# Two-layer stack of four recurrent mixers and a routed expert layer

A Trainium2 kernel in raw Bass, and a series of changes to it. Each change is traced through the code, then its result is given.

Activations stay on chip in `arena`, which is cut into 101 pages of 512 columns that different stages reuse under different names. The sync engine streams 212 weight blocks per layer through a four-slot ring, and the Tensor engine multiplies them into PSUM banks that Activation and Vector empty. Each layer normalises its input, runs four recurrent mixers, projects the result back into `XT`, and then runs a router with 128 expert blocks. No scheduler orders the engines: every dependency between engines is a semaphore, and the `Tally` class keeps running counts so that `done` waits for an engine's own instruction and `take` waits for the next signal of another engine. A `take` that is left out or added therefore shifts the value of every later `take` of that semaphore on that engine, until the code sets that count anew.

## The inputs

The reference program's inputs, by name, type and shape:

~~~text
x: float32 [1, 512, 1024]
norm_mix: float32 [2, 1024]
norm_ffn: float32 [2, 1024]
norm_final: float32 [1024]
w_in: float32 [2, 1024, 6680]
w_out: float32 [2, 2048, 1024]
gdn_conv_w: float32 [2, 4, 1536]
gdn_a_log: float32 [2, 4]
gdn_dt_bias: float32 [2, 4]
gdn_norm: float32 [2, 128]
hgrn_lb_logits: float32 [2, 512]
hgrn_norm: float32 [2, 128]
lru_conv_w: float32 [2, 4, 512]
lru_conv_b: float32 [2, 512]
lru_w_a: float32 [2, 4, 128, 128]
lru_b_a: float32 [2, 512]
lru_w_x: float32 [2, 4, 128, 128]
lru_b_x: float32 [2, 512]
lru_lambda: float32 [2, 512]
gla_w_gate: float32 [2, 16, 256]
gla_b_gate: float32 [2, 256]
gla_norm: float32 [2, 128]
peer_w_q: float32 [2, 1024, 2048]
peer_sub_keys: float32 [2, 8, 2, 128, 128]
peer_u: float32 [2, 16384, 1024]
peer_v: float32 [2, 16384, 1024]
~~~

## The kernel

This version passes the check below. Parts that the changes do not touch are left out, as marked.

~~~python
from contextlib import ExitStack
import numpy as np
import concourse.bass as bass
from concourse import mybir
F32 = mybir.dt.float32
BF16 = mybir.dt.bfloat16
U16 = mybir.dt.uint16
U32 = mybir.dt.uint32
ALU = mybir.AluOpType
ACT = mybir.ActivationFunctionType
AX = mybir.AxisListType
P = 128
T = 512
D = 1024
L = 2
KC = D // P
C = P
NC = T // C
NH = 4
NM = 2 * D // P
EPS = 1e-6
PH, NK, TK = 8, 128, 16
LEVELS = [1 << n for n in range(7)]
BIG = -3.0e38
LN_FLOOR = 2.0 ** -63
XT, HT, RING, YT = 0, 8, 16, 24
NPAGES = 101
RING_SLOTS = 4
C_IN, C_X, C_R, C_I, C_A, SMALL = 89, 67, 71, 75, 79, 83
A_IN, A_Q, A_K, A_V, A_ROWG, A_ROWB, A_EXPG = 40, 53, 57, 61, 65, 66, 67
A_DEC, A_ATT, A_X, A_XT, A_MS, A_R, A_P, A_KD, A_BV, A_S, A_VN = 71, 75, 40, 44, 48, 52, 67, 79, 83, 87, 88
LB_K, L_B, L_E, L_QS, L_KS, L_ATT, L_KD, L_O, L_S = 40, 44, 48, 53, 57, 61, 67, 71, 66
B_Q, B_F, B_V = 89, 93, 97
D_Q, D_K, D_F, D_V = 75, 79, 83, 85
R_Q, R_SK, R_SC, R_TMP, R_CAND, R_EQ, R_SM, R_SEL = 24, 40, 44, 48, 49, 53, 57, 61
V_BUF, GELU, IJW, G_BUF = 24, 32, 34, 37
OH_B, OH_A = 24, 28
CHUNK_I = 64
GRP = 4
PC = {}
_at = 0
for _name, _n in (("norm_mix", 8), ("norm_ffn", 8), ("conv_a", 48), ("gdn_norm", 1), ("hgrn_norm", 1), ("gla_norm", 1),
                  ("conv_c", 16), ("conv_cb", 4), ("b_a", 4), ("b_x", 4), ("lam", 4), ("gla_b", 2), ("lb", 8),
                  ("a_log", 1), ("dt", 1), ("norm_final", 8)):
    PC[_name] = (_at, _n)
    _at += _n
NPC = _at
N_IN = 44 + 8
N_STREAM = N_IN + 16 + 16 + NK
class Tally:
    def __init__(self, eng):
        self.eng, self.put, self.got = eng, {}, {}
    def tell(self, ins, sem):
        ins.then_inc(sem, 1)
        self.put[sem] = self.put.get(sem, 0) + 1
    def done(self, ins, sem):
        self.tell(ins, sem)
        self.eng.wait_ge(sem, self.put[sem])
    def take(self, sem, n=1):
        self.got[sem] = self.got.get(sem, 0) + n
        self.eng.wait_ge(sem, self.got[sem])
def build_program(nc, x, wstream, pcol, small, wgate, skeys, vexp, const_f, const_m, out):
    with ExitStack() as ctx:
        def sb(name, shape, dt=F32):
            return ctx.enter_context(nc.sbuf_tensor(name, shape, dt))
        sems = {}
        def sem(name):
            sems[name] = ctx.enter_context(nc.semaphore(name))
            return sems[name]
        arena = sb("arena", [P, NPAGES * T])
        cf = sb("cf", [P, 2 * P])
# ... lines 72 to 76 left out
        ps = ctx.enter_context(nc.psum_tensor("ps", [P, 8, T], F32))
        def pg(a, n=1):
            return arena[:, a * T:(a + n) * T]
        def pg3(a, n, w=T):
            return arena[:, a * T:a * T + n * w].rearrange("p (n t) -> p n t", t=w)
        def par(name, k=0, n=1):
            o = PC[name][0] + k
            return pc[:, o:o + n]
        ident = cf[:, 0:P]
        iota = cf[:, P:2 * P]
        m_ge = cm[:, 7 * P:8 * P]
        def m_level(n):
            return cm[:, n * P:(n + 1) * P]
        eps_c, lamc, lbc, lb1, tmpc = cols[:, 0:1], cols[:, 1:5], cols[:, 5:9], cols[:, 9:13], cols[:, 13:17]
        alog_e, one_c = cols[:, 17:18], cols[:, 18:19]
# ... lines 92 to 97 left out
        x_ready, sq_ready, norm_sum, norm_root, h_ready = map(sem, ("x_ready", "sq_ready", "norm_sum", "norm_root", "h_ready"))
        block_done, evac_done = sem("block_done"), sem("evac_done")
        par_act, par_dve, ones_ready = sem("par_act"), sem("par_dve"), sem("ones_ready")
        tm_done, tm_evac = sem("tm_done"), sem("tm_evac")
        xc_ready, cgate_done, cgate_evac, loga_ready, cexp_ready, cm_ready, csqrt_ready, c_done = map(
            sem, ("xc_ready", "cgate_done", "cgate_evac", "loga_ready", "cexp_ready", "cm_ready", "csqrt_ready", "c_done"))
        aconv_ready, silu_ready, rows_raw, rows_done = map(sem, ("aconv_ready", "silu_ready", "rows_raw", "rows_done"))
        asq_ready, asum_done, aroot_ready, qk_ready = map(sem, ("asq_ready", "asum_done", "aroot_ready", "qk_ready"))
        sp_in, sp_ln = sem("sp_in"), sem("sp_ln")
        bc_done, bc_used, expg_ready, col_done, dec_in, dec_exp, dec_ready = map(
            sem, ("bc_done", "bc_used", "expg_ready", "col_done", "dec_in", "dec_exp", "dec_ready"))
        prod_done, prod_used, tr_done, tr_used = map(sem, ("prod_done", "prod_used", "tr_done", "tr_used"))
        amat_ready, lev_masked, lev_p, lev_pc, lev_d, lev_x = map(sem, ("amat_ready", "lev_masked", "lev_p", "lev_pc", "lev_d", "lev_x"))
# ... lines 111 to 128 left out
        def slot(s, w=P):
            return arena[:, (RING + 2 * s) * T:(RING + 2 * s + 2) * T].rearrange("p (k m) -> p k m", m=w)
# ... lines 131 to 133 left out
        def _(sp):
            t = Tally(sp)
            sp.dma_start(pg(XT, KC), x).then_inc(x_loaded, 16)
            sp.dma_start(cf[:, :], const_f).then_inc(c_loaded, 16)
            sp.dma_start(cm[:, :], const_m).then_inc(c_loaded, 16)
            for l in range(L):
                if l:
# ... lines 141 to 145 left out
                for n in range(N_IN + 32):
                    k = base + n
                    if k >= RING_SLOTS:
                        sp.wait_ge(block_done, k - RING_SLOTS + 1)
                    sp.dma_start(arena[:, (RING + 2 * (n % 4)) * T:(RING + 2 * (n % 4) + 2) * T], wstream[k]).then_inc(ring_loaded[n % 4], 16)
                    if n == N_IN + 16:
# ... lines 152 to 154 left out
                for ch in range(NK // CHUNK_I):
                    with sp.Fori(0, g_chunk) as g:
                        for s in range(GRP):
                            sp.wait_ge(block_done, g * GRP + (k0 + ch * CHUNK_I + s - RING_SLOTS + 1))
                            sp.dma_start(arena[:, (RING + 2 * s) * T:(RING + 2 * s + 2) * T],
                                         wstream[bass.ds(g * GRP + (k0 + ch * CHUNK_I + s), 1)].rearrange("a p n -> p (a n)")
# ... lines 161 to 168 left out
        JOBS = 45 + 16
        @block.tensor
        def _(pe):
# ... lines 172 to 174 left out
            def norm():
                t.take(sq_ready, 2)
                for k in range(KC):
                    ins = pe.matmul(ps[:, 7, :], ones[:, :], pg(YT + k), start=k == 0, stop=k == KC - 1)
                t.tell(ins, norm_sum)
                t.take(h_ready)
            def bank():
                if jobs[0] >= 2:
                    t.take(evac_done)
                jobs[0] += 1
                return (jobs[0] - 1) % 2
            def next_slot():
                s = nblk[0] % RING_SLOTS
                pe.wait_ge(ring_loaded[s], 16 * (nblk[0] // RING_SLOTS + 1))
                nblk[0] += 1
                return s
            def project(n):
                for _ in range(n):
                    b, s = bank(), next_slot()
                    for k in range(KC):
                        ins = pe.matmul(ps[:, b, :], slot(s)[:, k, :], hT[:, k, :], start=k == 0, stop=k == KC - 1)
                    ins.then_inc(block_done, 1)
            def project_small():
                b = bank()
                sw = arena[:, SMALL * T:SMALL * T + 768].rearrange("p (k m) -> p k m", m=96)
                for k in range(KC):
                    ins = pe.matmul(ps[0:96, b, :], sw[:, k, :], hT[:, k, :], start=k == 0, stop=k == KC - 1)
                t.tell(ins, rows_raw)
            def project_tokens():
                for q in range(4):
                    s = next_slot()
                    for k in range(2):
                        for c in range(NC):
                            ins = pe.matmul(ps[:, 2 + c, :], hT[:, 2 * q + k, c * C:(c + 1) * C], slot(s, T)[:, k, :],
                                            start=q == 0 and k == 0, stop=q == 3 and k == 1)
                    ins.then_inc(block_done, 1)
                t.take(tm_evac)
            def group_c():
                sw = arena[:, SMALL * T + 768:SMALL * T + 1792].rearrange("p (g m) -> p g m", m=P)
                for g in range(4):
                    t.take(xc_ready)
                    if g:
                        t.take(cgate_evac)
                    pe.matmul(ps[:, 6, :], sw[:, g, :], pg(C_X + g), start=True, stop=True)
                    t.tell(pe.matmul(ps[:, 7, :], sw[:, 4 + g, :], pg(C_X + g), start=True, stop=True), cgate_done)
                t.take(cgate_evac)
            def level_systems(b):
                return [(b, c) for c in range(NC)]
            def transposes(src, use):
                for b in range(NH):
                    for c in range(NC):
                        ins = pe.transpose(ps[:, 2 + b, c * C:(c + 1) * C], src[:, b, c * C:(c + 1) * C], ident)
                    t.tell(ins, tr_done)
                t.take(tr_used, 4)
            def group_a():
# ... lines 230 to 277 left out
                S, VN, R, ATT, KD = pg3(A_S, NH, C), pg3(A_VN, NH, C), pg3(A_R, NH, C), pg3(A_ATT, NH), pg3(A_KD, NH)
# ... lines 279 to 298 left out
            def head_norm():
                for h in range(NH):
                    t.take(osq_ready)
                    t.tell(pe.matmul(ps[:, 2 + h, :], ones[:, :], pg(L_E + h), start=True, stop=True), osum_done)
                t.take(oroot_ready, 4)
            def gate_d():
                for m in range(2):
                    ins = pe.matmul(ps[:, 2 + m, :], wg[64:80, m * P:(m + 1) * P], lowrank, start=True, stop=True)
                t.tell(ins, dgate_done)
            def linear(qa, ka, va):
                qT, kT, QS, KS = pg3(qa, NH), pg3(ka, NH), pg3(L_QS, NH), pg3(L_KS, NH)
                ATT, KD, S, V = pg3(L_ATT, NH), pg3(L_KD, NH), pg3(L_S, NH, C), pg3(va, NC)
                t.take(la_ready)
                for n in range(8):
                    a, b = (kT, qT) if n == 0 else (KS, QS)
                    if n:
                        t.take(la_q)
                        t.take(la_k)
                    for h in range(NH):
                        if n:
                            t.take(la_used)
                        for c in range(NC):
                            q = slice(c * C, (c + 1) * C)
                            ins = pe.matmul(ps[:, 2 + h, q], a[:, h, q], b[:, h, q], start=True, stop=True)
                        t.tell(ins, la_att)
                t.take(la_used, 4)
                t.take(la_q)
                t.take(la_k)
                transposes(KS, None)
                t.take(s_ready)
                for c in range(NC):
                    q = slice(c * C, (c + 1) * C)
                    for h in range(NH):
                        pe.matmul(ps[:, 4, h * C:(h + 1) * C], S[:, h, :], QS[:, h, q], start=True, stop=False)
                        ins = pe.matmul(ps[:, 4, h * C:(h + 1) * C], V[:, c, h * C:(h + 1) * C], ATT[:, h, q], start=False, stop=True)
                    t.tell(ins, o_done)
                    for h in range(NH):
                        ins = pe.matmul(ps[:, 5, h * C:(h + 1) * C], KD[:, h, q], V[:, c, h * C:(h + 1) * C], start=True, stop=True)
                    t.tell(ins, s_done)
                    t.take(s_ready)
                    t.take(o_used)
            def out_projection():
                t.take(y_ready, 4)
                for m in range(8):
                    if m >= 2:
                        t.take(op_used)
                    for half in range(2):
                        s = next_slot()
                        for k in range(8):
                            ins = pe.matmul(ps[:, 6 + m % 2, :], slot(s)[:, k, :], yT[:, 8 * half + k, :],
                                            start=half == 0 and k == 0, stop=half == 1 and k == 7)
                        ins.then_inc(block_done, 1)
                t.take(op_used, 2)
            def router(l):
# ... lines 353 to 371 left out
            def build_gates(l, ch):
                base = (l * 2 + ch) * (T // 8)
                hb, ha = pg3(OH_B, 16, P), pg3(OH_A, 16, CHUNK_I)
                with pe.Fori(0, T // 16) as i:
                    for half in range(2):
                        pe.wait_ge(hot_ready, i * 2 + (base + half + 1))
                        pe.wait_ge(gate_stored, i * 2 + (base + half + 1))
                        for k in range(8):
                            ins = pe.matmul(ps[:, half, k * CHUNK_I:(k + 1) * CHUNK_I], hb[:, 8 * half + k, :], ha[:, 8 * half + k, :], start=True, stop=True)
                        ins.then_inc(outer_done, 1)
            def experts(l, ch):
                g0 = l * n_grp + ch * g_chunk
                pe.wait_ge(gate_stored, (l * 2 + ch + 1) * (T // 8) + 2)
                with pe.Fori(0, g_chunk) as g:
                    for b in range(GRP):
                        pe.wait_ge(ring_loaded[b], g * 16 + 16 * ((N_STREAM * l + N_IN + 32) // 4 + ch * g_chunk + 1))
                        pe.wait_ge(gelu_ready, g * GRP + (g0 * GRP + b + 1))
                        for k in range(KC):
                            ins = pe.matmul(ps[:, b % 2, :], slot(b)[:, k, :], hT[:, k, :], start=k == 0, stop=k == KC - 1)
                        ins.then_inc(block_done, 1)
                    pe.wait_ge(v_loaded, g * 16 + 16 * (g0 + 1))
                    for m in range(8):
# ... lines 394 to 403 left out
            for k in range(3):
                pe.matmul(ps[:, 6, 0:P], ones[:, :], ones[:, :], start=True, stop=True).then_inc(mix_done if k == 2 else outer_done, 1)
            for l in range(L):
                norm()
# ... lines 408 to 433 left out
        def _(act):
            t = Tally(act)
            def f(out_, in_, func, sem_=None, **kw):
                t.done(act.activation(out_, in_, func, **kw), sem_ or act_step)
            def norm(l, first, scale=1.0 / D):
                if first and l == 0:
                    act.wait_ge(x_loaded, 16)
                elif first:
                    act.wait_ge(acc_done, 4 + l * n_grp * 8)
                else:
                    t.take(x_ready)
                for k in range(2):
                    f(pg(YT + 4 * k, 4), pg(XT + 4 * k, 4), ACT.Square, sq_ready)
                t.take(norm_sum)
                f(pg(YT + 8), ps[:, 7, :], ACT.Sqrt, norm_root, scale=scale, bias=eps_c)
            jobs = [0]
            def evacs(n, write):
                for m in range(n):
                    t.take(block_done)
                    write(m, ps[:, jobs[0] % 2, :])
                    jobs[0] += 1
            def softplus_tail(z, tmp, sig_):
                f(tmp, z, ACT.Abs)
                f(tmp, tmp, ACT.Exp, scale=-1.0)
                f(tmp, tmp, ACT.Ln, sig_, bias=1.0)
            def params(l):
                act.wait_ge(p_loaded, 32 * (l + 1))
                f(alog_e[0:4], par("a_log")[0:4], ACT.Exp)
                softplus_tail(par("lam", 0, 4), tmpc, par_act)
                t.take(par_dve)
                f(lbt[:, 0:8], lbt[:, 0:8], ACT.Exp, par_act)
            def tokens(dst):
                t.take(block_done, 4)
                f(pg(dst, 4), ps[:, 2:6, :], ACT.Copy, tm_evac)
            def store(dst):
                return lambda m, src: f(pg(dst + m), src, ACT.Copy, evac_done)
            def head_norm(o):
                for h in range(NH):
                    f(pg(L_E + h), pg(o + h), ACT.Square, osq_ready)
                for h in range(NH):
                    t.take(osum_done)
                    f(pg(L_QS + h), ps[:, 2 + h, :], ACT.Sqrt, oroot_ready, scale=1.0 / P, bias=eps_c)
            def recurrence(o, delta):
                for c in range(NC):
                    q = slice(c * C, (c + 1) * C)
                    if delta:
                        t.take(vn_done)
                        f(pg(A_VN), ps[:, 3, :], ACT.Copy, vn_ready)
                    t.take(o_done)
                    f(pg3(o, NH)[:, :, q], ps[:, 4, :].rearrange("p (h t) -> p h t", h=NH), ACT.Copy, o_used)
            def linear(f_page, k_page, b_page, n_level_signals):
                for n in range(1, 9):
                    t.take(la_diff)
                    f(pg(L_E, 4), pg(L_E, 4), ACT.Abs)
                    if n == 8:
                        f(pg(L_B, 4), pg(L_B, 4), ACT.Exp)
                    f(pg(L_E, 4), pg(L_E, 4), ACT.Exp, la_e, scale=-1.0)
                for h in range(NH):
                    t.take(tr_done)
                    f(pg(L_KD + h), ps[:, 2 + h, :], ACT.Copy, tr_used)
                recurrence(L_O, False)
                head_norm(L_O)
            t.take(ones_ready)
            for k in range(4):
                f(ps[:, k % 2, k:k + 1], ones[:, 0:1], ACT.Copy, gate_stored if k < 2 else gelu_ready)
            for l in range(L):
                norm(l, True)
# ... lines 501 to 510 left out
                row_g, row_b, row_t = (arena[0:4, a * T:(a + 1) * T] for a in (A_ROWG, A_ROWB, A_S))
                f(row_g, src[0:4], ACT.Identity, bias=par("dt")[0:4])
                f(lowrank, src[64:80], ACT.Copy)
                f(row_b, src[32:36], ACT.Sigmoid, evac_done)
# ... lines 515 to 524 left out
                t.take(c_done)
                for m in range(12):
                    t.take(aconv_ready)
                    f(pg(A_Q + m), pg(A_Q + m), ACT.Silu)
                    t.take(block_done)
                    src = ps[:, jobs[0] % 2, :]
                    jobs[0] += 1
                    if m < 4:
                        f(pg(B_Q + m), src, ACT.Silu, evac_done)
                    elif m < 8:
                        f(pg(YT + m), src, ACT.Silu, evac_done)
                    else:
                        f(pg(B_F + m - 8), src, ACT.Copy, evac_done)
                tokens(B_V)
                for m in range(8):
                    f(pg(A_X + m), pg(A_Q + m), ACT.Square, asq_ready)
                for m in range(8):
                    t.take(asum_done)
                    if m == 4:
                        t.take(qk_ready)
                    f(pg(A_MS + m % 4), ps[:, 6 + m % 2, :], ACT.Sqrt, aroot_ready, bias=eps_c)
                t.take(qk_ready)
                t.take(bc_done)
                f(pg(A_EXPG, 4), ps[:, 2:6, :], ACT.Exp, expg_ready)
                t.take(dec_in)
                f(pg(A_DEC, 4), pg(A_DEC, 4), ACT.Exp)
                f(cols[:, 52:84], cols[:, 52:84], ACT.Exp, dec_exp)
                for dst, scale in ((A_KD, kdc), (A_BV, bct)):
                    for h in range(NH):
                        t.take(tr_done)
                        for c in range(NC):
                            col = scale[:, h * NC + c:h * NC + c + 1] if dst == A_KD else scale[:, c * NH + h:c * NH + h + 1]
                            f(pg3(dst, NH)[:, h, c * C:(c + 1) * C], ps[:, 2 + h, c * C:(c + 1) * C], ACT.Copy,
                              tr_used if c == NC - 1 else None, scale=col)
                t.take(bc_done)
                for n in range(7):
                    for b in range(NH):
                        t.take(lev_p)
                        f(pg(A_P + b), ps[:, 2 + b, :], ACT.Copy, lev_pc)
                recurrence(A_V, True)
                head_norm(A_V)
                t.take(dk_clear)
                for m in range(2):
                    t.take(block_done)
                    src = ps[:, jobs[0] % 2, :]
                    jobs[0] += 1
                    f(pg(D_Q + 2 * m), src, ACT.Copy, scale=64 ** -0.5)
                    f(pg(D_Q + 2 * m + 1), src, ACT.Copy, evac_done, scale=64 ** -0.5)
                for m in range(2):
                    t.take(block_done)
                    src = ps[:, jobs[0] % 2, :]
                    jobs[0] += 1
                    f(pg(D_K + 2 * m)[0:64], src[0:64], ACT.Copy)
                    f(pg(D_K + 2 * m + 1)[64:128], src[64:128], ACT.Copy, evac_done)
                evacs(4, lambda m, src: f(pg(YT + 12 + m), src, ACT.Silu, evac_done))
                tokens(D_V)
                t.take(sp_in)
                softplus_tail(pg(D_F, 2), pg(L_E, 2), sp_ln)
                f(pg(LB_K, 4), pg(B_F, 4), ACT.Sigmoid, scale=-1.0)
                f(pg(B_F, 4), pg(B_F, 4), ACT.Sigmoid, la_sig)
                t.take(la_lnin)
                f(pg(B_F, 4), pg(B_F, 4), ACT.Ln, la_ln)
                linear(B_F, LB_K, L_B, 9)
                linear(D_F, D_K, L_B, 9)
                norm(l, False)
                t.got[block_done] += 16
                evacs(16, store(R_Q))
                def scores(tile):
                    t.take(sc_done)
                    if tile:
                        t.take(sc_used)
                    f(pg(R_SC, 4), ps[:, 2:6, :], ACT.Copy, sc_evac)
                scores(0)
                for tile in range(NC):
                    if tile + 1 < NC:
                        scores(tile + 1)
                    t.take(best_ready)
                    best = pg(R_SM + 3)[:, 0:P]
                    f(best, best, ACT.Exp, best_exp)
                t.take(sc_used)
                for tile in range(NC):
                    t.take(selt_done)
                    f(pg3(IJW, 3)[:, :, tile * C:(tile + 1) * C], ps[:, 6, 0:3 * P].rearrange("p (k t) -> p k t", k=3), ACT.Copy, selt_evac)
                for ch in range(NK // CHUNK_I):
                    base = (l * 2 + ch) * (T // 8)
                    if ch:
                        act.wait_ge(mix_done, (l * n_grp + ch * g_chunk) * 8 + 1)
                    with act.Fori(0, T // 16) as i:
                        for half in range(2):
                            act.wait_ge(outer_done, i * 2 + (base + half + 3))
                            act.activation(gates[:, :, bass.ds(i * 16 + 8 * half, 8)],
                                           ps[:, half, :].rearrange("p (n i) -> p i n", n=8), ACT.Copy).then_inc(gate_stored, 1)
                    g0 = l * n_grp + ch * g_chunk
                    k0 = l * N_STREAM + N_IN + 32 + ch * CHUNK_I
                    with act.Fori(0, g_chunk) as g:
                        for b in range(GRP):
                            act.wait_ge(block_done, g * GRP + (k0 + b + 1))
                            act.wait_ge(coef_ready, g * GRP + (g0 * GRP + b + 1))
                            act.activation(pg(GELU + b % 2), ps[:, b % 2, :], ACT.Gelu_apprx_tanh).then_inc(gelu_ready, 1)
                t.got[block_done] = (l + 1) * N_STREAM
            norm(L, True)
        @block.vector
        def _(dve):
            t = Tally(dve)
            mul, add, sub = ALU.mult, ALU.add, ALU.subtract
            def v(ins, sem_=None):
                t.done(ins, sem_ or dve_step)
            def tt(o, a, b, op, sem_=None):
                v(dve.tensor_tensor(o, a, b, op), sem_)
            def ts(o, a, s1, s2, op0, op1=None, sem_=None):
                v(dve.tensor_scalar(o, a, s1, s2, op0, op1) if op1 is not None else dve.tensor_scalar(o, a, s1, s2, op0), sem_)
            def stt(o, a, s, b, op0, op1, sem_=None):
                v(dve.scalar_tensor_tensor(out=o, in0=a, scalar=s, in1=b, op0=op0, op1=op1), sem_)
            def norm(name):
                t.take(norm_root)
                v(dve.reciprocal(pg(YT + 8), pg(YT + 8)))
                for k in range(KC):
                    stt(pg(HT + k), pg(XT + k), par(name, k), pg(YT + 8), mul, mul, h_ready if k == KC - 1 else None)
            def conv(src, w, dst, bias, sem_):
                if bias is None:
                    ts(dst, src[:, 0:T], w(0), None, mul)
                else:
                    ts(dst, src[:, 0:T], w(0), bias, mul, add)
                for k in range(1, 4):
                    stt(dst, src[:, k:k + T], w(k), dst, mul, add, sem_ if k == 3 else None)
            def params(l):
                dve.wait_ge(p_loaded, 32 * (l + 1))
# ... lines 652 to 665 left out
            def heads(a, n=NH):
                return pg3(a, n)
            def chunks(a):
                return pg(a, 4).rearrange("p (s t) -> p s t", t=C)
            def head_norm(o, y, wname):
                for h in range(NH):
                    t.take(oroot_ready)
                    v(dve.reciprocal(pg(L_QS + h), pg(L_QS + h)))
                    stt(pg(o + h), pg(o + h), par(wname), pg(L_QS + h), mul, mul)
                    tt(pg(YT + y + h), pg(YT + y + h), pg(o + h), mul, y_ready if h == NH - 1 else None)
            def state_update(S, col, c):
                t.take(s_done)
                for h in range(NH):
                    stt(S[:, h, :], S[:, h, :], col(h, c), ps[:, 5, h * C:(h + 1) * C], mul, add, s_ready if h == NH - 1 else None)
            def linear(q, k, v_):
                tt_mask = ident.unsqueeze(1).broadcast_to([P, NC, C])
                v(dve.memset(pg(L_S), 0.0), la_ready)
                for n in range(9):
                    if n:
                        s2 = 2 * LEVELS[min(n, 7) - 1]
                        at = s2 // 2 - 1 if n < 8 else C - 1
                        bv = pg(L_B, 4).rearrange("p (s t) -> p s t", t=s2)
                        ev = pg(L_E, 4).rearrange("p (s t) -> p s t", t=s2)
                        if n > 1:
                            t.take(la_k)
                        tt(ev, bv, bv[:, :, at:at + 1].broadcast_to([P, 4 * T // s2, s2]), sub, la_diff)
                        t.take(la_e)
                        tt(pg(L_QS, 4), pg(q, 4), pg(L_E if n < 8 else L_B, 4), mul, la_q)
                    if n == 8:
                        break
                    for h in range(NH):
                        t.take(la_att)
                        dst = pg3(L_ATT, NH)[:, h, :].rearrange("p (c t) -> p c t", t=C)
                        src = ps[:, 2 + h, :].rearrange("p (c t) -> p c t", t=C)
                        if n == 0:
                            tt(dst, src, tt_mask, mul, la_used)
                        else:
                            v(dve.copy_predicated(dst, m_level(n - 1).bitcast(U16).unsqueeze(1).broadcast_to([P, NC, C]), src), la_used)
                t.take(la_k)
                v(dve.memset(pg(L_S), 0.0), s_ready)
                for c in range(NC):
                    state_update(pg3(L_S, NH, C), lambda h, c: pg3(L_B, NH)[:, h, (c + 1) * C - 1:(c + 1) * C], c)
            def scan_chunks(dst, src, data0):
                for c in range(NC):
                    q = slice(c * C, (c + 1) * C)
                    v(dve.tensor_tensor_scan(dst[:, q], data0, src[:, q], 0.0, mul, add))
            def router(l):
                sc, cand, eq = pg3(R_SC, 16, P), pg3(R_CAND, 8, 256), pg(R_EQ, 4)
                tmp, tmp2 = pg(R_TMP)[:, 0:P], pg(R_TMP)[:, P:P + 256]
                m0, m1, m2, m3 = (pg(R_SM + k) for k in range(4))
                top_s = m0[:, 0:256].rearrange("p (h k) -> p h k", k=TK)
                top_i = m0[:, 256:512].bitcast(U32).rearrange("p (h k) -> p h k", k=TK)
                top_f = m1[:, 0:256]
                best_s = m1[:, 256:384].rearrange("p (h k) -> p h k", k=TK)
                best_u = m1[:, 384:512].bitcast(U32)
                rank_f = [m2[:, 0:P], m2[:, P:2 * P]]
                rank_u = [m2[:, 2 * P:3 * P].bitcast(U32), m2[:, 3 * P:4 * P].bitcast(U32)]
                e, total = m3[:, 0:P], m3[:, P:P + 8]
                def top16(scores, work, s, i):
                    v(dve.max(s[:, 0:8], scores))
                    v(dve.max_index(i[:, 0:8], s[:, 0:8], scores))
                    v(dve.match_replace(work, s[:, 0:8], scores, BIG))
                    v(dve.max(s[:, 8:16], work))
                    v(dve.max_index(i[:, 8:16], s[:, 8:16], work))
                for tile in range(NC):
                    t.take(sc_evac)
                    sel = pg(R_SEL + tile)
                    for hp in range(16):
                        top16(sc[:, hp, :], tmp, top_s[:, hp, :], top_i[:, hp, :])
                    v(dve.tensor_copy(top_f, m0[:, 256:512].bitcast(U32)), sc_used)
                    ts4 = m0[:, 0:256].rearrange("p (h s k) -> p h s k", s=2, k=TK)
                    tf4 = top_f.rearrange("p (h s k) -> p h s k", s=2, k=TK)
# ... lines 738 to 793 left out
            for l in range(L):
                j0 = l * JOBS
                a_in, c_in = pg3(A_IN, 12, T + 3), pg3(C_IN, 4, T + 3)
                t.take(norm_root)
                t.got[norm_root] -= 1
                v(dve.memset(a_in[:, :, 0:3], 0.0))
                v(dve.memset(c_in[:, :, 0:3], 0.0))
# ... lines 801 to 805 left out
                for m in range(12):
                    if m == 4:
                        dve.wait_ge(cgate_evac, 4 * (l + 1))
                        for g in range(4):
                            ts(pg(C_R + g), pg(C_R + g), lamc[:, g:g + 1], None, mul, None, loga_ready if g == 3 else None)
                        t.take(cexp_ready)
                        tt(pg(C_R, 4), pg(C_A, 4), pg(C_A, 4), mul)
# ... lines 813 to 818 left out
                        tt(pg(YT + 8, 4), pg(YT + 8, 4), pg(C_X, 4), mul, y_ready)
                        v(dve.memset(pg(D_K, 4), 0.0), c_done)
                    dve.wait_ge(evac_done, j0 + 8 + m + 1)
                    conv(a_in[:, m, :], lambda k: par("conv_a", 4 * m + k), pg(A_Q + m), None, aconv_ready)
                row_g, row_t = (arena[0:4, a * T:(a + 1) * T] for a in (A_ROWG, A_S))
                t.take(sp_ln)
                stt(row_g, row_g, 0.0, row_t, ALU.max, add)
                ts(row_t, row_g, alog_e[0:4], -1.0, mul, mul)
                for c in range(NC):
                    q = slice(c * C, (c + 1) * C)
                    v(dve.tensor_tensor_scan(row_g[:, q], ones[0:4, :], row_t[:, q], 0.0, mul, add), rows_done if c == NC - 1 else None)
                for m in range(8):
                    t.take(aroot_ready)
                    v(dve.reciprocal(pg(A_MS + m % 4), pg(A_MS + m % 4)))
                    stt(pg(A_Q + m), pg(A_Q + m), P ** -0.5 if m < 4 else 1.0, pg(A_MS + m % 4), mul, mul, qk_ready if m in (3, 7) else None)
                t.take(col_done)
                v(dve.tensor_copy(cols[:, 20:52], ps[:, 6, 0:32]))
                t.take(bc_done)
                t.take(expg_ready)
                for h in range(NH):
                    for c in range(NC):
                        ts(chunks(A_DEC)[:, h * NC + c, :], ps[:, 2 + h, c * C:(c + 1) * C], gct[:, c * NH + h:c * NH + h + 1], 0.0, sub, ALU.min)
                last = ps[:, 2:6, C - 1:T:C]
                tt(kdc.rearrange("p (h c) -> p h c", h=NH), last, gct.rearrange("p (c h) -> p h c", h=NH), sub)
                v(dve.tensor_copy(glc.rearrange("p (h c) -> p h c", h=NH), last), dec_in)
                v(dve.memset(tmpc, 0.0), bc_used)
                t.take(dec_exp)
                tt(chunks(A_DEC), chunks(A_DEC), m_ge.unsqueeze(1).broadcast_to([P, 16, C]), mul)
                for h in range(NH):
                    t.take(prod_done)
                    tt(pg(A_ATT + h), ps[:, 2 + h, :], pg(A_DEC + h), mul, prod_used)
                for h in range(NH):
                    t.take(prod_done)
                    tt(pg(A_DEC + h), ps[:, 2 + h, :], pg(A_DEC + h), mul, prod_used)
                t.take(bc_done)
                tt(pg(A_DEC, 4), pg(A_DEC, 4), ps[:, 2:6, :], mul)
                tt(pg(A_Q, 4), pg(A_Q, 4), pg(A_EXPG, 4), mul)
                tt(pg(A_K, 4), pg(A_K, 4), pg(A_EXPG, 4), mul)
                tt(pg(A_K, 4), pg(A_K, 4), ps[:, 2:6, :], mul)
                for a in (A_X, A_XT):
                    v(dve.tensor_copy(chunks(a), ident.unsqueeze(1).broadcast_to([P, 16, C])), amat_ready if a == A_XT else None)
                for n in range(7):
                    for b in range(NH):
                        t.take(lev_d)
# ... lines 863 to 872 left out
                for m in range(2):
                    ts(pg(D_F + m), ps[:, 2 + m, :], par("gla_b", m), -1.0, add, mul, sp_in if m else None)
                t.take(sp_ln)
                stt(pg(D_F, 2), pg(D_F, 2), 0.0, pg(L_E, 2), ALU.max, add)
# ... lines 877 to 892 left out
                for m in range(8):
                    dve.wait_ge(block_done, l * N_STREAM + N_IN + 2 * m + 2)
                    tt(pg(XT + m), pg(XT + m), ps[:, 6 + m % 2, :], add, op_used)
                v(dve.memset(tmpc, 0.0), x_ready)
# ... lines 897 to 902 left out
        def _(pool):
            t = Tally(pool)
            pool.wait_ge(c_loaded, 32)
            def linear(k):
                for n in range(1, 9):
                    t.take(la_e)
                    t.take(la_att, NH)
                    t.done(pool.tensor_tensor(pg(L_KS, 4), pg(k, 4), pg(L_E, 4), ALU.mult), la_k)
            for l in range(L):
                t.take(amat_ready)
                for n in range(7):
                    for b in range(NH):
                        if n:
                            t.take(lev_p)
                        t.done(pool.tensor_tensor(pg(A_MS + b).rearrange("p (c t) -> p c t", t=C),
                                                  pg(A_DEC + b).rearrange("p (c t) -> p c t", t=C),
                                                  m_level(n).unsqueeze(1).broadcast_to([P, NC, C]), ALU.mult), lev_masked)
                t.take(lev_p, NH)
                linear(LB_K)
                linear(D_K)
def constants():
    j, i = np.arange(P)[:, None], np.arange(P)[None, :]
    f = np.concatenate([np.eye(P), np.broadcast_to(i, (P, P))], 1).astype(np.float32)
    masks = [(j // (2 * s) == i // (2 * s)) & (j // s % 2 == 0) & (i // s % 2 == 1) for s in LEVELS] + [i >= j]
    return f, np.concatenate(masks, 1).astype(np.float32)
def lay_out(a):
    def blocks(w):
        r, c = w.shape
        return w.reshape(r // P, P, c // P, P).transpose(2, 1, 0, 3).reshape(c // P, P, -1)
    def columns(p):
        return p.reshape(-1, P).T
    stream, pcol, small, wgate = [], [], [], []
    for l in range(L):
        w = a["w_in"][l]
        o = np.cumsum([0, 512, 512, 512, 512, 4, 4, 512, 512, 512, 512, 512, 512, 256, 256, 512, 512, 16])
        aq, ak, av, az, aa, ab, bq, bf, bi, bg, cx, cg, dq, dk, dv, dg, dlr = (w[:, o[k]:o[k + 1]] for k in range(17))
        def tokens(v):
            return v.reshape(4, 2, P, T).transpose(0, 2, 1, 3).reshape(4, P, -1)
        stream += [blocks(m) for m in (cx, cg, aq, ak, av, az, bq, bg, bf)] + [tokens(bi)]
        stream += [blocks(m) for m in (dq, dk, dg)] + [tokens(dv)]
        wo = blocks(a["w_out"][l]).reshape(8, P, 2, D).transpose(0, 2, 1, 3).reshape(16, P, D)
        stream += [wo, blocks(a["peer_w_q"][l])]
        stream.append(a["peer_u"][l].reshape(NK, P, KC, P).transpose(0, 3, 2, 1).reshape(NK, P, D))
        rows = np.zeros((D, 96), np.float32)
        rows[:, 0:4], rows[:, 32:36], rows[:, 64:80] = aa, ab, dlr
        small.append(np.concatenate([rows.reshape(KC, P, 96).transpose(1, 0, 2).reshape(P, -1)] +
                                    [a[k][l].transpose(1, 0, 2).reshape(P, -1) for k in ("lru_w_a", "lru_w_x")], 1))
        wgate.append(a["gla_w_gate"][l])
        c = np.zeros((P, NPC), np.float32)
        for name, val in (("norm_mix", columns(a["norm_mix"][l])), ("norm_ffn", columns(a["norm_ffn"][l])),
                          ("conv_a", a["gdn_conv_w"][l].reshape(4, 12, P).transpose(2, 1, 0).reshape(P, 48)),
                          ("gdn_norm", columns(a["gdn_norm"][l])), ("hgrn_norm", columns(a["hgrn_norm"][l])),
                          ("gla_norm", columns(a["gla_norm"][l])),
                          ("conv_c", a["lru_conv_w"][l].reshape(4, 4, P).transpose(2, 1, 0).reshape(P, 16)),
                          ("conv_cb", columns(a["lru_conv_b"][l])), ("b_a", columns(a["lru_b_a"][l])),
                          ("b_x", columns(a["lru_b_x"][l])), ("lam", columns(a["lru_lambda"][l])),
                          ("gla_b", columns(a["gla_b_gate"][l])), ("norm_final", columns(a["norm_final"]))):
            c[:, PC[name][0]:PC[name][0] + PC[name][1]] = val
        for k in range(L):
            at = PC["lb"][0] + 4 * k
            c[:, at:at + 4] = columns(a["hgrn_lb_logits"][k])
        c[0:4, PC["a_log"][0]], c[0:4, PC["dt"][0]] = a["gdn_a_log"][l], a["gdn_dt_bias"][l]
        pcol.append(c)
    const_f, const_m = constants()
    sk = a["peer_sub_keys"].reshape(L, 16, NK, P).transpose(0, 3, 1, 2).reshape(L, P, 16 * NK)
    return {
        "x": a["x"][0].T.reshape(KC, P, T).transpose(1, 0, 2).reshape(P, KC * T),
        "wstream": np.concatenate(stream, 0), "pcol": np.stack(pcol), "small": np.stack(small),
        "wgate": np.stack(wgate), "skeys": sk, "vexp": a["peer_v"].reshape(L * NK // GRP, GRP, P, D),
        "const_f": const_f, "const_m": const_m,
    }
def kernel(**inputs):
    import concourse.bacc as bacc
    import ml_dtypes
    from concourse.bass_utils import run_bass_kernel_spmd
    arrays = {k: np.ascontiguousarray(v) for k, v in lay_out({k: np.asarray(v) for k, v in inputs.items()}).items()}
    arrays["const_m"] = arrays["const_m"].astype(ml_dtypes.bfloat16)
    nc = bacc.Bacc("TRN2", target_bir_lowering=False, num_devices=1)
    aps = {k: nc.dram_tensor(f"in_{k}", v.shape, mybir.dt.from_np(v.dtype), kind="ExternalInput").ap() for k, v in arrays.items()}
    out = nc.dram_tensor("out_0", (P, KC * T), F32, kind="ExternalOutput").ap()
    build_program(nc, out=out, **aps)
    r = run_bass_kernel_spmd(nc, [{f"in_{k}": v for k, v in arrays.items()}], core_ids=[0])
    y = np.asarray(r.results[0]["out_0"])
    return y.reshape(P, KC, T).transpose(2, 1, 0).reshape(1, T, D)
~~~

## The check

Each version is built for the chip and then run in the instruction-level simulator with its race detector on. The run must end, and the outputs must be finite and agree with the reference within bounds. A version can fail by a data race (a PSUM bank conflict among them), a semaphore race, a deadlock, NaN or inf, wrong values, a read of memory that it has not written, or a refusal by the build. The simulator fills memory that was never written with NaN and refuses most reads of bytes that still belong to an earlier tile.

## Change 1, to the kernel above

~~~diff
--- before.py
+++ after.py
@@ -540,10 +540,9 @@
                     f(pg(A_X + m), pg(A_Q + m), ACT.Square, asq_ready)
                 for m in range(8):
                     t.take(asum_done)
-                    if m == 4:
-                        t.take(qk_ready)
+                    if m >= 4:
+                        t.take(qk_ready, 1 if m == 4 else 0)
                     f(pg(A_MS + m % 4), ps[:, 6 + m % 2, :], ACT.Sqrt, aroot_ready, bias=eps_c)
-                t.take(qk_ready)
                 t.take(bc_done)
                 f(pg(A_EXPG, 4), ps[:, 2:6, :], ACT.Exp, expg_ready)
                 t.take(dec_in)
~~~

The change has the Activation engine wait on `qk_ready` from `m == 4` on, counting one signal there and none afterwards, and drops the wait after the loop. Two things are to be checked: whether each `ACT.Sqrt` write to `A_MS + m % 4` follows Vector's last read of that page in every layer, and whether the `A_EXPG` write follows all earlier uses of its pages.

Vector raises `qk_ready` by `qk_ready if m in (3, 7)`, two signals a layer and four over `L = 2`. For each `m` it reads page `A_MS + m % 4` in `reciprocal` and in `stt`, and Activation rewrites the same four pages for `m` from 4 to 7. In layer 0, `t.take(qk_ready, 1 if m == 4 else 0)` waits for 1 four times over, and that signal follows Vector's reads for `m` 0 to 3.

In layer 1 the same line raises Activation's count from 1 to 2. Vector gave its second signal in layer 0, at `m == 7`, so the wait is met on arrival; the signal for layer 1's `m == 3` is the third. The `ACT.Sqrt` for `m == 4` can then overwrite page `A_MS` while Vector still multiplies `pg(A_Q)` by it for `m == 0`.

`A_EXPG` shares pages 67 to 70 with `C_X`, whose read by Vector completes before `c_done`, which Activation takes earlier. The unordered write to `A_MS` in layer 1 is a data race.

Verdict: it fails with a data race.

Result: the version failed with a data race.

~~~text
RaceCondition: Single-core race (core 0)
WRITE(arena) without proper synchronization with prior op READ(arena) which is DVE instruction #3560, but this WRITE is only synchronized with DVE instructions through #3552.
Prior Instruction I-10898 : DVE TensorScalarPtr wait:S[dve_step]>=888 out=[dt.float32@arena_set+27136:[[51712, 128], [1, 512]]] in=[dt.float32@arena_set+27136:[[51712, 128], [1, 512]], 0.08838834764831845, dt.float32@arena_set+24576:[[51712, 128], [1, 512]]] op0=AluOpType.mult reverse0=False op1=AluOpType.mult reverse1=False apply_transpose=False is_tensor_scalar_addr=False is_scalar_tensor_tensor=True is_tensor_tensor_scan=False negate_second_output=False  update:S[dve_step]++1
[cut]
~~~

## Change 2, to the kernel above

~~~diff
--- before.py
+++ after.py
@@ -556,7 +556,6 @@
                             col = scale[:, h * NC + c:h * NC + c + 1] if dst == A_KD else scale[:, c * NH + h:c * NH + h + 1]
                             f(pg3(dst, NH)[:, h, c * C:(c + 1) * C], ps[:, 2 + h, c * C:(c + 1) * C], ACT.Copy,
                               tr_used if c == NC - 1 else None, scale=col)
-                t.take(bc_done)
                 for n in range(7):
                     for b in range(NH):
                         t.take(lev_p)
@@ -587,7 +586,6 @@
                 linear(B_F, LB_K, L_B, 9)
                 linear(D_F, D_K, L_B, 9)
                 norm(l, False)
-                t.got[block_done] += 16
                 evacs(16, store(R_Q))
                 def scores(tile):
                     t.take(sc_done)
@@ -601,7 +599,6 @@
                     t.take(best_ready)
                     best = pg(R_SM + 3)[:, 0:P]
                     f(best, best, ACT.Exp, best_exp)
-                t.take(sc_used)
                 for tile in range(NC):
                     t.take(selt_done)
                     f(pg3(IJW, 3)[:, :, tile * C:(tile + 1) * C], ps[:, 6, 0:3 * P].rearrange("p (k t) -> p k t", k=3), ACT.Copy, selt_evac)
@@ -701,7 +698,6 @@
                             tt(dst, src, tt_mask, mul, la_used)
                         else:
                             v(dve.copy_predicated(dst, m_level(n - 1).bitcast(U16).unsqueeze(1).broadcast_to([P, NC, C]), src), la_used)
-                t.take(la_k)
                 v(dve.memset(pg(L_S), 0.0), s_ready)
                 for c in range(NC):
                     state_update(pg3(L_S, NH, C), lambda h, c: pg3(L_B, NH)[:, h, (c + 1) * C - 1:(c + 1) * C], c)
~~~

The change removes Activation's second `bc_done` wait, its `t.got[block_done] += 16` and its last `sc_used` wait, and Vector's last `la_k` wait in `linear`. Two things are to be checked: whether each `evacs(16, store(R_Q))` wait on `block_done` names the query block it copies, and whether each layer's `bc_done` wait before `A_EXPG` is met only by that layer's signal.

`out_projection` raises `block_done` 16 times a layer. Vector's `dve.wait_ge(block_done, l * N_STREAM + N_IN + 2 * m + 2)` places those signals at 53 to 68 in layer 0, so the query blocks are 69 to 84. `t.got[block_done] += 16` carried Activation's count past the 16; without it `evacs(16, store(R_Q))` waits for 53 to 68. All have arrived, because `norm(l, False)` takes `x_ready`, which Vector gives after seeing 68.

Activation thus writes `pg(YT + 8)` with `ACT.Sqrt` and runs straight into the copies. `YT` and `R_Q` are both 24. The first eight copies land on squares whose matmuls ended before `norm_sum`. The ninth writes `R_Q + 8`, which is `YT + 8`, while Vector's `norm` still reads that page in its eight `stt` steps. This is a data race in layer 0.

Vector takes `bc_done` twice in layer 0, so it reaches 2 there. Activation's single take in layer 1 waits for 2 and holds nothing back before `A_EXPG`. That second fault comes a layer later.

Verdict: it fails with a data race.

Result: the version failed with a data race.

~~~text
RaceCondition: Single-core race (core 0)
WRITE(arena) without proper synchronization with prior op READ(arena) which is DVE instruction #471, but this WRITE is only synchronized with DVE instructions through #467.
Prior Instruction I-8669 : DVE TensorScalarPtr wait:S[dve_step]>=267 out=[dt.float32@arena_set+5120:[[51712, 128], [1, 512]]] in=[dt.float32@arena_set+1024:[[51712, 128], [1, 512]], dt.float32@pc_set+10:[[119, 128], [1, 1]], dt.float32@arena_set+16384:[[51712, 128], [1, 512]]] op0=AluOpType.mult reverse0=False op1=AluOpType.mult reverse1=False apply_transpose=False is_tensor_scalar_addr=False is_scalar_tensor_tensor=True is_tensor_tensor_scan=False negate_second_output=False  update:S[dve_step]++1
[cut]
~~~

## Change 3, to the kernel above

~~~diff
--- before.py
+++ after.py
@@ -540,10 +540,9 @@
                     f(pg(A_X + m), pg(A_Q + m), ACT.Square, asq_ready)
                 for m in range(8):
                     t.take(asum_done)
-                    if m == 4:
-                        t.take(qk_ready)
+                    if m >= 4:
+                        t.take(qk_ready, 1 if m == 4 else 0)
                     f(pg(A_MS + m % 4), ps[:, 6 + m % 2, :], ACT.Sqrt, aroot_ready, bias=eps_c)
-                t.take(qk_ready)
                 t.take(bc_done)
                 f(pg(A_EXPG, 4), ps[:, 2:6, :], ACT.Exp, expg_ready)
                 t.take(dec_in)
@@ -556,7 +555,6 @@
                             col = scale[:, h * NC + c:h * NC + c + 1] if dst == A_KD else scale[:, c * NH + h:c * NH + h + 1]
                             f(pg3(dst, NH)[:, h, c * C:(c + 1) * C], ps[:, 2 + h, c * C:(c + 1) * C], ACT.Copy,
                               tr_used if c == NC - 1 else None, scale=col)
-                t.take(bc_done)
                 for n in range(7):
                     for b in range(NH):
                         t.take(lev_p)
@@ -587,7 +585,6 @@
                 linear(B_F, LB_K, L_B, 9)
                 linear(D_F, D_K, L_B, 9)
                 norm(l, False)
-                t.got[block_done] += 16
                 evacs(16, store(R_Q))
                 def scores(tile):
                     t.take(sc_done)
@@ -601,7 +598,6 @@
                     t.take(best_ready)
                     best = pg(R_SM + 3)[:, 0:P]
                     f(best, best, ACT.Exp, best_exp)
-                t.take(sc_used)
                 for tile in range(NC):
                     t.take(selt_done)
                     f(pg3(IJW, 3)[:, :, tile * C:(tile + 1) * C], ps[:, 6, 0:3 * P].rearrange("p (k t) -> p k t", k=3), ACT.Copy, selt_evac)
@@ -701,7 +697,6 @@
                             tt(dst, src, tt_mask, mul, la_used)
                         else:
                             v(dve.copy_predicated(dst, m_level(n - 1).bitcast(U16).unsqueeze(1).broadcast_to([P, NC, C]), src), la_used)
-                t.take(la_k)
                 v(dve.memset(pg(L_S), 0.0), s_ready)
                 for c in range(NC):
                     state_update(pg3(L_S, NH, C), lambda h, c: pg3(L_B, NH)[:, h, (c + 1) * C - 1:(c + 1) * C], c)
@@ -834,13 +829,13 @@
                 t.take(col_done)
                 v(dve.tensor_copy(cols[:, 20:52], ps[:, 6, 0:32]))
                 t.take(bc_done)
-                t.take(expg_ready)
                 for h in range(NH):
                     for c in range(NC):
                         ts(chunks(A_DEC)[:, h * NC + c, :], ps[:, 2 + h, c * C:(c + 1) * C], gct[:, c * NH + h:c * NH + h + 1], 0.0, sub, ALU.min)
                 last = ps[:, 2:6, C - 1:T:C]
                 tt(kdc.rearrange("p (h c) -> p h c", h=NH), last, gct.rearrange("p (c h) -> p h c", h=NH), sub)
                 v(dve.tensor_copy(glc.rearrange("p (h c) -> p h c", h=NH), last), dec_in)
+                t.take(expg_ready)
                 v(dve.memset(tmpc, 0.0), bc_used)
                 t.take(dec_exp)
                 tt(chunks(A_DEC), chunks(A_DEC), m_ge.unsqueeze(1).broadcast_to([P, 16, C]), mul)
~~~

The change rearranges Activation's `qk_ready` waits, removes its second `bc_done` wait, `block_done` adjustment and last `sc_used` wait, drops Vector's last `la_k` wait and moves its `expg_ready` wait later. Two things are to be checked: whether Activation's and Vector's accesses to `ps[:, 2:6, :]` stay properly ordered, and whether each `evacs(16, store(R_Q))` wait on `block_done` names the block it copies.

Activation and Vector each take `bc_done` for the first time in layer 0, so a single signal releases both. Activation then reads PSUM banks 2 to 5 in `f(pg(A_EXPG, 4), ps[:, 2:6, :], ACT.Exp, expg_ready)`. Vector reads `ps[:, 2 + h, c * C:(c + 1) * C]` in 16 `ts` steps that begin in bank 2, and then `last` for `kdc` and for `glc`. `t.take(expg_ready)`, which made Vector wait for the end of the `ACT.Exp`, now stands after all 18 reads, so the two engines can be in bank 2 on all partitions together.

The Trainium skill's page on PSUM says that two engines in one bank and quadrant collide even when both only read, that the hardware does not arbitrate, and that colliding reads mostly return wrong data. The fault would show on a chip too.

Without `t.got[block_done] += 16`, `evacs(16, store(R_Q))` waits for signals 53 to 68 of `out_projection`, not 69 to 84 of the queries. That second fault lies later in layer 0, so the bank conflict is met first.

Verdict: it fails with a data race.

Result: the version failed with a data race.

~~~text
PsumBankConflict: PSUM bank conflict (core 0): DVE READ(ps) and the earlier Activation READ(ps) both use PSUM bank 2, partitions 0-31, and nothing orders them: the earlier instruction is Activation instruction #95 and engine DVE is only synchronized with Activation instructions through #94. Two engines may not access one 2048-byte PSUM bank within the same 32-partition quadrant at the same time, reads included and whether or not their bytes overlap (here partitions 0-127 on Activation and 0-127 on DVE): the bank is one single-ported RAM per partition and the hardware does not arbitrate. On trn2 the NEFF runs to completion and NRT reports TRAINIUM_NC_ERROR_TYPE_PSUM_COLLISION (NRT_EXEC_COMPLETED_WITH_ERR, code 1004), a colliding read can return corrupted data and a colliding Activation or DVE write is mostly dropped; measured for every pairing of a PE write, an Activation read or write and a DVE read or write in one block, clean across quadrants and across banks. Order the two with a semaphore wait, or put them on different banks. (neuron-cc's scheduler fences such pairs, in a pass concourse does not run; Tile serializes the accesses to each PSUM bank.)
[cut]
~~~

## Change 4, to the kernel above

~~~diff
--- before.py
+++ after.py
@@ -701,7 +701,6 @@
                             tt(dst, src, tt_mask, mul, la_used)
                         else:
                             v(dve.copy_predicated(dst, m_level(n - 1).bitcast(U16).unsqueeze(1).broadcast_to([P, NC, C]), src), la_used)
-                t.take(la_k)
                 v(dve.memset(pg(L_S), 0.0), s_ready)
                 for c in range(NC):
                     state_update(pg3(L_S, NH, C), lambda h, c: pg3(L_B, NH)[:, h, (c + 1) * C - 1:(c + 1) * C], c)
~~~

The change removes the Vector engine's last `la_k` wait in `linear`, the one before `L_S` is cleared. Two things are to be checked: whether every Vector write to `L_E` in the second `linear` of a layer and in later layers follows Pool's read of the previous contents, and whether Pool's last read of `L_E` precedes the `ACT.Square` writes to it in `head_norm`.

Pool raises `la_k` eight times per `linear`, once after each read of `L_E`. Vector keeps the takes for `n` 2 to 8, seven a call, so in the second call it waits for 8 to 14 while Pool's signals there are 9 to 16, and the lag grows by one per call. The Tensor engine still takes all eight. For `n` 1 to 7 its `t.take(la_k)` stands before the matmuls that raise `la_att`, and Vector takes four `la_att` at step `n` before it writes `ev` at `n + 1`. The write at `n = 1` of a later call follows `state_update`, whose `s_done` comes from matmuls behind the eighth `la_k`.

Activation takes `tr_done` four times in `linear` before `head_norm` writes `pg(L_E + h)`. `transposes(KS, None)` raises it after the eighth `t.take(la_k)`, so Pool's last read is over.

The earlier clear touches page 66 only. Pool uses pages 40 to 43 or 79 to 82, 48 to 51 and 57 to 60, and the Tensor engine reads `S` only after `s_ready`.

Verdict: it passes the check.

Result: the version passed the check.
